# A change to a kernel

A Trainium2 kernel in raw Bass for eight cores. Each change is traced through the code before it is run; then its result is given, and at the end why.

## The inputs

From the reference program:

~~~python
D_MODEL = 1024
BATCH = 16
SEQ = 2048
DEPTH = 1
HEAD_DIM = 64
HEADS_PER_GROUP = 4
ATTN_GROUPS = ((128, 1), (512, 4), (2048, 16))
N_ATTN_HEADS = HEADS_PER_GROUP * len(ATTN_GROUPS)
ATTN_OUT_W = HEADS_PER_GROUP * HEAD_DIM
ROPE_DIM = HEAD_DIM // 4
ROPE_THETA = 500000.0
BLOCK = 128
SSM_CH_PER_GROUP = 16
SSM_GROUPS = 32
SSM_W = SSM_CH_PER_GROUP * SSM_GROUPS
SSM_STATE = 64
D_FF = -(-8 * D_MODEL // (3 * 256)) * 256
QKV_W = 3 * N_ATTN_HEADS * HEAD_DIM
GATE_W = 2 * D_MODEL
IN_W = QKV_W + SSM_W + GATE_W
RMS_EPS = 1e-6
NEG_INF = -1e30
def setup_inputs(seed: int = 0) -> dict:
    key = jax.random.key(seed)
    ks = jax.random.split(key, 24)
    f32 = jnp.float32
    nrm = lambda k, shape, scale: jax.random.normal(k, shape, f32) * scale
    x = jax.random.normal(ks[0], (BATCH, SEQ, D_MODEL), f32)
    norm_mix_g = 1.0 + nrm(ks[1], (DEPTH, D_MODEL), 0.05)
    w_in = nrm(ks[2], (DEPTH, D_MODEL, IN_W), D_MODEL ** -0.5)
    n_idx = jnp.arange(SSM_STATE, dtype=f32)
    ssm_a_re = -0.5 * jnp.exp(nrm(ks[3], (DEPTH, SSM_GROUPS, SSM_STATE), 0.05))
    ssm_a_im = math.pi * n_idx + nrm(ks[4], (DEPTH, SSM_GROUPS, SSM_STATE), 0.01)
    ssm_log_dt = jax.random.uniform(ks[5], (DEPTH, SSM_GROUPS), f32, math.log(1e-3), math.log(1e-1))
    ssm_b_re = nrm(ks[6], (DEPTH, SSM_GROUPS, SSM_STATE, SSM_CH_PER_GROUP), (2.0 * SSM_CH_PER_GROUP) ** -0.5)
    ssm_b_im = nrm(ks[7], (DEPTH, SSM_GROUPS, SSM_STATE, SSM_CH_PER_GROUP), (2.0 * SSM_CH_PER_GROUP) ** -0.5)
    ssm_c_re = nrm(ks[8], (DEPTH, SSM_GROUPS, SSM_CH_PER_GROUP, SSM_STATE), SSM_STATE ** -0.5)
    ssm_c_im = nrm(ks[9], (DEPTH, SSM_GROUPS, SSM_CH_PER_GROUP, SSM_STATE), SSM_STATE ** -0.5)
    ssm_d = nrm(ks[10], (DEPTH, SSM_GROUPS, SSM_CH_PER_GROUP), 1.0)
    w_glu = nrm(ks[11], (DEPTH, SSM_W, 2 * D_MODEL), SSM_W ** -0.5)
    w_attn_out = nrm(ks[12], (DEPTH, ATTN_OUT_W, D_MODEL), ATTN_OUT_W ** -0.5)
    w_out = nrm(ks[13], (DEPTH, D_MODEL, D_MODEL), D_MODEL ** -0.5)
    norm_ffn_g = 1.0 + nrm(ks[14], (DEPTH, D_MODEL), 0.05)
    w_ffn_gate = nrm(ks[15], (DEPTH, D_MODEL, D_FF), D_MODEL ** -0.5)
    w_ffn_up = nrm(ks[16], (DEPTH, D_MODEL, D_FF), D_MODEL ** -0.5)
    w_ffn_down = nrm(ks[17], (DEPTH, D_FF, D_MODEL), D_FF ** -0.5)
    norm_final_g = 1.0 + nrm(ks[18], (D_MODEL,), 0.05)
    return {"x": x, "norm_mix_g": norm_mix_g, "w_in": w_in,
            "ssm_a_re": ssm_a_re, "ssm_a_im": ssm_a_im, "ssm_log_dt": ssm_log_dt,
            "ssm_b_re": ssm_b_re, "ssm_b_im": ssm_b_im, "ssm_c_re": ssm_c_re,
            "ssm_c_im": ssm_c_im, "ssm_d": ssm_d, "w_glu": w_glu,
            "w_attn_out": w_attn_out, "w_out": w_out, "norm_ffn_g": norm_ffn_g,
            "w_ffn_gate": w_ffn_gate, "w_ffn_up": w_ffn_up, "w_ffn_down": w_ffn_down,
            "norm_final_g": norm_final_g}
~~~

## The kernel

This version passes the check below. Parts that the changes do not touch are left out, as marked.

~~~python
import math
from contextlib import ExitStack
import numpy as np
import ml_dtypes
import concourse.bass as bass
import concourse.mybir as mybir
from concourse.bass_utils import run_bass_kernel_spmd
F32 = mybir.dt.float32
BF16 = mybir.dt.bfloat16
AF = mybir.ActivationFunctionType
ALU = mybir.AluOpType
NCORES = 8
S = 2048
D = 1024
NSEQ = 2
DFF = 2816
NFC = DFF // 128
GROUPS = ((128, 1), (512, 4), (2048, 16))
MAGIC = 12582912.0
L = 16
NJ = L + 1
MAT_W = 5120
MAT_M3, MAT_M4, MAT_A, MAT_B = 1536, 2560, 3584, 4096
# ... lines 24 to 30 stand in the diff
class Signals:
    def __init__(self, nc, stack):
        self.nc, self.stack, self.made = nc, stack, {}
    def __getitem__(self, name):
        if name not in self.made:
            self.made[name] = self.stack.enter_context(self.nc.semaphore(name))
        return self.made[name]
def build_program():
    nc = bass.Bass("TRN2", target_bir_lowering=False)
    def din(name, shape, dt=F32):
        return nc.dram_tensor(name, list(shape), dt, kind="ExternalInput").ap()
    x = din("x", [NSEQ * S, D])
    wqkv = din("wqkv", [3, 128, 8 * 768])
    wu = din("wu", [128, 8 * 512])
    wdp = din("wdp", [4, 128, 26 * 256])
    wout = din("wout", [128, 8 * D])
    wgu = din("wgu", [11, 128, 16 * 256])
    wfd = din("wfd", [DFF, D])
    gains = din("gains", [3, D])
    s_lam = din("s_lam", [128, 96])
    s_b = din("s_b", [128, 2 * 512])
    s_c = din("s_c", [128, 2 * 512])
    s_d = din("s_d", [128, 128])
    c_cst = din("c_cst", [128, 8 + NJ])
    c_mrow = din("c_mrow", [128, 128])
    c_ident = din("c_ident", [128, 128], BF16)
    c_smask = din("c_smask", [128, 512], BF16)
    c_ropec = din("c_ropec", [128, 768])
    c_ropes = din("c_ropes", [128, 768])
    out = nc.dram_tensor("out", [NSEQ * S, D], F32, kind="ExternalOutput").ap()
# ... lines 61 to 65 left out
    with ExitStack() as top:
        top.enter_context(nc.allow_non_contiguous_dma(reason="strided token rows"))
        sg = Signals(nc, top)
# ... lines 69 to 73 left out
        identb = sb(top, "identb", [128, 128], BF16)
# ... lines 75 to 80 left out
        gain_at = -(-nc.sbuf_base // 32) * 32
        gain0 = sb(top, "gain0", [128, D], F32)
        r16 = sb(top, "r16", [128, 32], F32)
        ph = sb(top, "ph", [128, 32], F32)
        def small(name):
            return [sb(top, f"{name}{i}", [128, 1], F32) for i in range(2)]
        ss, rs = small("ss"), small("rs")
        fss, frs, oss, ors = small("fss"), small("frs"), small("oss"), small("ors")
        Z0 = -(-nc.sbuf_base // 1024) * 1024
        def at(name, kb, cols, dt=BF16):
            return nc.alloc_sbuf_tensor_at(name, [128, cols], dt, offset=Z0 + int(kb * 1024))
        h_fm = at("h_fm", 139, 8 * S)
        yact_fm = at("yact_fm", 171, 4 * S)
        attn_fm = at("attn_fm", 187, 2 * S)
        H3 = h_fm[:].rearrange("p (k t) -> p k t", k=8)
        AT3 = attn_fm[:].rearrange("p (j t) -> p j t", j=2)
        YA3 = yact_fm[:].rearrange("p (k t) -> p k t", k=4)
        xst = [at(f"xst{i}", kb, D, F32) for i, kb in enumerate((78, 82, 130, 134))]
        htm = [at(f"htm{i}", 86 + 2 * i, D) for i in range(2)]
        junk = at("junk", 90, D)
        wqs = [at(f"wg{i}", kb, 8 * 768) for i, kb in enumerate((92, 0))]
        W3s = [wqs[i][:].rearrange("p (k c) -> p k c", k=8) for i in (0, 1, 0)]
        vaug = [at(f"vaug{i}", 26 + 0.53125 * i, 260) for i in range(6)]
        qktm = [at(f"qktm{i}", 29.25 + i, 512) for i in range(3)]
        qkT = [at(f"qkT{i}", 32.25 + i, 512) for i in range(3)]
        prob = [at(f"prob{i}", 35.25 + 2 * i, 1024) for i in range(2)]
        probT = [at(f"probT{i}", 39.25 + 2 * i, 1024) for i in range(2)]
        ob = [at(f"ob{i}", 43.25 + 1.0625 * i, 264, F32) for i in range(4)]
        q8 = [at(f"q8{i}", 47.5 + 0.5 * i, 128, F32) for i in range(3)]
        rp = [[at(f"rp{i}_{k}", 49 + 0.5 * (2 * i + k), 128, F32) for k in range(2)] for i in range(3)]
# ... lines 111 to 117 stand in the diff
        den = at("den", 60.75, 4, F32)
        s_bs = at("s_bs", 68, 1024, F32)
        t5 = at("t5", 72, 512, F32)
        t6 = at("t6", 74, 512, F32)
        lam = at("lam", 76.5, 96, F32)
        dts, lrdt, tht, w1, w2, w3, nr, fre, fms = (at(n_, 76.875 + 0.125 * i, 32, F32)
                                                    for i, n_ in enumerate(("dts", "lrdt", "tht", "w1", "w2", "w3", "nr", "fre", "fms")))
        s_cs = at("s_cs", 104, 1024, F32)
        BX = at("BX", 108, 528, F32)
        BYs = at("BYs", 110.125, 512, F32)
        PR, PI, PRs, PIs, MAG, ANG, KT = (at(n_, 112.25 + 2.125 * i, NJ * 32, F32)
                                              for i, n_ in enumerate(("PR", "PI", "PRs", "PIs", "MAG", "ANG", "KT")))
        tq = at("tq", 120.75, 1024, F32)
        tr = at("tr", 124.75, 1024, F32)
        mrow = at("mrow", 138, 128, F32)
        s_ds = at("s_ds", 138.5, 128, F32)
        E = at("E", 12, 4 * NJ * 16, F32)
        te = at("te", 16.25, 4 * NJ * 16, F32)
        Qb = at("Qb", 20.5, 1024)
        KB = at("KB", 22.5, 256)
        MOa = [at(f"MOa{i}", kb, 1536) for i, kb in enumerate((187, 192))]
        MOb = [at(f"MOb{i}", kb, 1024) for i, kb in enumerate((190, 23))]
        tang = at("tang", 77, 2048, F32)
        tkk = at("tkk", 130, 2048, F32)
        wus = [at(f"wus{q_}", kb, 8 * 512) for q_, kb in enumerate((171, 77))]
        Y = at("Y", 61, 8192)
        U = at("U", 171, 8192)
        P1 = [at(f"P1{i}", 13 + i, 512) for i in range(2)]
        P2 = [at(f"P2{i}", 15 + i, 512) for i in range(2)]
        tab = [[at(f"tab{j}{k}", 17 + 4 * j + 2 * k, 512, F32) for k in range(2)] for j in range(2)]
        m1, m2, zz = (at(n_, 85 + 2 * i, 512, F32) for i, n_ in enumerate(("m1", "m2", "zz")))
        matg = [at(f"matg{i}", 117 + 3 * i, MAT_M3) for i in range(2)]
        maty = [at(f"maty{i}", 123 + 7 * i, MAT_W - MAT_M3) for i in range(2)]
        dpw = [at(f"dpw{i}", kb, 26 * 256) for i, kb in enumerate((104, 0, 117, 13))]
# ... lines 152 to 160 left out
        WGUt = [at(f"wgu{i}", kb, 16 * 256)
                for i, kb in enumerate((130, 104, 0, 117, 13, 139, 147, 155, 163, 171, 179))]
# ... lines 163 to 173 left out
        xr = [at(f"xr{i}", kb, D, F32) for i, kb in enumerate((72, 100))]
# ... lines 175 to 182 left out
        jv = cst[:, 8:8 + NJ].unsqueeze(2).to_broadcast([128, NJ, 32])
        def bc_j(t):
            return t[:].unsqueeze(1).to_broadcast([128, NJ, 32])
        def g16(ap):
            return ap.rearrange("p (g c) -> p g c", g=32)
        def bc16(ap):
            return ap.unsqueeze(2).to_broadcast([128, 32, 16])
        def powers(t, o, n):
            return t[:, 0:n * 32].rearrange("p (j g) -> p g j", g=32)[:, 4 * o:4 * o + 4, :].unsqueeze(3).to_broadcast([128, 4, n, 16])
        def chans(ap, o, n):
            return ap[:, 64 * o:64 * o + 64].rearrange("p (g c) -> p g c", g=4).unsqueeze(2).to_broadcast([128, 4, n, 16])
        def rope_part(t, gi, n):
            return t[:, gi * 256:(gi + n) * 256]
        def sp_setup_in(e):
# ... lines 197 to 199 left out
            e.dma_start(out=identb[:], in_=c_ident).then_inc(sg["ident_in"], 16)
# ... lines 201 to 279 left out
        def dve_table_step(e, ch, k):
            gs = slice(ch * 16, ch * 16 + 16)
            tv = tang[:].rearrange("p (g m) -> p g m", g=16)
            if k == 0:
# ... lines 284 to 287 left out
                e.tensor_tensor(out=tv, in0=ph[:, gs].unsqueeze(2).to_broadcast([128, 16, 128]),
                                in1=mrow[:].unsqueeze(1).to_broadcast([128, 16, 128]), op=ALU.mult).then_inc(sg["s_tstep"], 1)
# ... lines 290 to 338 left out
        def pe_mats_turn(e, o):
# ... lines 340 to 343 left out
            for i in range(8):
                ins = e.transpose(bfv(banks[6])[:, i * 128:(i + 1) * 128], Qb[:, i * 128:(i + 1) * 128], identb[:])
# ... lines 346 to 353 left out
        def act_mats_turn(e, o):
# ... lines 355 to 359 left out
            e.activation(out=m0[:, :, 0:128], in_=src, func=AF.Copy)
            e.activation(out=m0[:, :, 128:192], in_=src[:, :, 0:64], func=AF.Copy).then_inc(sg["s_m01"], 1)
        def act_mats_k(e, o):
# ... lines 363 to 365 left out
            e.activation(out=MOb[o % 2][:].rearrange("p (g n) -> p g n", g=4),
                         in_=E[:].rearrange("p (g n) -> p g n", g=4)[:, :, 16:272], func=AF.Copy).then_inc(sg["s_m3"], 1)
# ... lines 368 to 370 left out
            e.activation(out=KB[:, 16:256], in_=banks[6][:, 16:256], func=AF.Copy).then_inc(sg["s_kact"], 1)
# ... lines 372 to 401 left out
        for o_, s_ in enumerate(SETUP):
# ... lines 403 to 405 left out
        TURN_AT = {s_ + 3: o_ for o_, s_ in enumerate(SETUP)}
        K_AT = {s_ + 4: o_ for o_, s_ in enumerate(SETUP)}
        KDVE_AT = {s_ + 5: o_ for o_, s_ in enumerate(SETUP)}
        OUT_AT = {s_ + 4 - (o_ == 7): o_ for o_, s_ in enumerate(SETUP)}
        TOEP_AT = {s_ + 5 - (o_ == 7): o_ for o_, s_ in enumerate(SETUP)}
# ... lines 411 to 438 left out
        def pe_a(e, n):
# ... lines 440 to 442 left out
            for kc in range(8):
                ins = e.transpose(bfv(a_bank(n))[:, kc * 128:(kc + 1) * 128], htm[n % 2][:, kc * 128:(kc + 1) * 128], identb[:])
# ... lines 445 to 452 left out
        bAT = bfv(bPT).rearrange("p (h two i) -> p h two i", h=4, two=2)[:, :, 0, :]
        G1, G2 = 16, 32
        def tokv(ix, ap3):
            gi, dil, r_, n_, blk = BLOCKS[ix]
            return ap3.rearrange("p k (n i d) -> p k d n i", d=dil, i=128)[:, :, r_, n_, :]
        def fused(q, ix):
            return q == 1 or ix >= 16
        def att_rows(q, g, ix):
            gi, dil, r_, n_, blk = BLOCKS[ix]
            return att[g, q * S:(q + 1) * S, :].rearrange("(n i d) c -> d n i c", d=dil, i=128)[r_, n_]
        def heads(ap):
            return ap.rearrange("p (h e) -> p h e", h=4)
        def of_par(ap, par):
            return ap.rearrange("p (j par) -> p par j", par=2)[:, par, :]
# ... lines 467 to 469 left out
        for q_, first in enumerate((30, 26)):
# ... lines 471 to 476 left out
        T_TAIL = 2 * NBLK
# ... lines 478 to 498 left out
        def pe_c(e, q, t):
# ... lines 500 to 511 left out
            if t in UT_AT[q]:
# ... lines 513 to 519 left out
                for gl in range(4):
                    for k in range(2):
                        o_ = (gl * 2 + k) * 128
                        ins = e.transpose(bfv(t_bank(q, o))[:, o_:o_ + 128], YF[:, o * 4 + gl, k, :], identb[:])
# ... lines 524 to 568 left out
            if t in YT_AT[q]:
                ch = YT_AT[q][t]
                e.wait_ge(sg["c_gelu"], 2 * (q * 8 + 2 * ch + 2))
                for i in range(2):
                    for s_ in range(8):
                        ins = e.transpose(bfv(bC[i])[:, s_ * 128:(s_ + 1) * 128], Y4[:, i * 8 + s_, ch * 128:(ch + 1) * 128], identb[:])
                    ins.then_inc(sg["c_ytr"], 1)
        def act_c(e, q, t):
            if t in U_AT[q]:
# ... lines 578 to 582 left out
                e.activation(out=YI[:, :, L - 1 - i, :], in_=u_bank(q, i)[:, :].rearrange("p (g c) -> p g c", g=32), func=AF.Copy).then_inc(sg["c_u"], 1)
# ... lines 584 to 592 left out
            if t in YT_AT[q]:
                ch = YT_AT[q][t]
                e.wait_ge(sg["c_ytr"], q * 8 + ch * 2 + 2)
                e.activation(out=YA3[:, ch, :].rearrange("p (m s) -> p m s", s=L)[:, :, 8:16],
                             in_=bfv(bC[1]).rearrange("p (s m) -> p m s", s=8), func=AF.Copy).then_inc(sg["c_ycopyA"], 1)
        def dve_c(e, q, t):
            if t - 2 in GS_AT[q]:
# ... lines 600 to 604 left out
                for gl in range(4):
                    ms = slice(gl * 128, (gl + 1) * 128)
                    g = o * 4 + gl
                    ins = e.tensor_tensor_scan(out=zz[:, ms], data0=r16[:, g:g + 1].to_broadcast([128, 128]), data1=m1[:, ms],
# ... lines 609 to 631 left out
        def pool_c(e, q, t):
            if t - 2 in GS_AT[q]:
# ... lines 634 to 640 left out
                for k, P in enumerate((P1, P2)):
# ... lines 642 to 678 left out
        def pe_b(e, q):
            N0 = q * NBLK
            def proj(ix):
                n = N0 + ix
# ... lines 683 to 691 left out
                if ix >= 1:
                    e.wait_ge(sg["b_evac"], n)
                    e.wait_ge(sg["b_qkT"], N0 + max(ix - 1, 1))
# ... lines 695 to 697 left out
            def transp(ix):
                n = N0 + ix
                e.wait_ge(sg["b_rope"], n + 1)
                if ix >= 1:
                    e.wait_ge(sg["b_qkT"], n)
                    e.wait_ge(sg["b_evac"], N0 + min(ix + 2, NBLK))
                else:
                    e.wait_ge(sg["b_evac"], n + 1)
                for j in range(4):
                    ins = e.transpose(bT[:, j * 128:(j + 1) * 128], qktm[ix % 3][:, j * 128:(j + 1) * 128], identb[:])
                ins.then_inc(sg["b_tr"], 1)
            def scores(ix):
                n = N0 + ix
                kcur, kprev = qkT[ix % 3], qkT[(ix - 1) % 3]
                e.wait_ge(sg["b_qkT"], n + 1)
                lo = 0 if BLOCKS[ix][3] > 0 else 128
                for par in range(2):
                    if ix >= 1:
                        e.wait_ge(sg["b_exp"], 2 * (n - 1) + 1 + par)
                    if not fused(q, ix):
                        e.matmul(bS2[par][:, :].rearrange("p (j k) -> p j k", j=2)[:, :, lo:256], lhsT=identb[:],
                                 rhs=smask[:].rearrange("p (j k) -> p j k", j=2)[:, :, lo:256], start=True, stop=False)
                    pb = par * 64
                    for jj in range(2):
                        lhs = kcur[pb:pb + 64, jj * 128:(jj + 1) * 128]
                        ks = slice((2 + jj) * 128, (3 + jj) * 128)
                        if BLOCKS[ix][3] > 0:
                            e.matmul(bS2[par][:, jj * 256:jj * 256 + 128], lhsT=lhs, rhs=kprev[pb:pb + 64, ks], start=fused(q, ix), stop=fused(q, ix))
                        ins = e.matmul(bS2[par][:, jj * 256 + 128:jj * 256 + 256], lhsT=lhs, rhs=kcur[pb:pb + 64, ks], start=fused(q, ix), stop=fused(q, ix) or jj == 1)
                    ins.then_inc(sg["b_score"], 1)
            def pt(ix):
                n = N0 + ix
# ... lines 730 to 735 stand in the diff
                        ins = e.transpose(bfv(bPT)[:, c_:c_ + 128], prob[ix % 2][:, c_:c_ + 128], identb[:])
                ins.then_inc(sg["b_pt"], 1)
            def pv(ix):
                n = N0 + ix
                prev = BLOCKS[ix][3] > 0
                e.wait_ge(sg["b_ptcopy"], n + 1)
                if q == 1 and ix == 0:
                    e.wait_ge(sg["d_x1"], 32)
                if 1 <= ix <= G1:
                    e.wait_ge(sg["b_o"], q * 16 + ix)
                elif ix > G1:
                    e.wait_ge(sg["b_fold"], q * 32 + ix - G1)
                for h in range(4):
                    dst = bO65[:, h * 65:(h + 1) * 65]
                    vs = slice(h * 65, (h + 1) * 65)
                    if prev:
                        e.matmul(dst, lhsT=probT[ix % 2][:, 2 * h * 128:(2 * h + 1) * 128], rhs=vaug[(ix - 1) % 6][:, vs], start=True, stop=False)
# ... lines 753 to 765 stand in the diff
            for k_ in range(4):
                if q == 0:
                    pe_a(e, k_)
                if k_ == 1:
                    transp(0)
                if k_ < 3:
                    proj(k_)
            e.wait_ge(sg["smask_in"], 16 * (q + 1))
            for ix in range(NBLK):
                scores(ix)
                if ix + 1 < NBLK:
                    transp(ix + 1)
                if q == 0 and ix + 4 < 16:
                    pe_a(e, ix + 4)
                if q == 1 and ix < 4:
                    pe_a(e, LATE + ix)
                if q == 0 and ix in TURN_AT:
                    pe_mats_turn(e, TURN_AT[ix])
# ... lines 784 to 791 stand in the diff
                    proj(ix + 3)
# ... lines 793 to 805 stand in the diff
                n = N0 + ix
                k = ix % 3
                e.wait_ge(sg["b_pqk"], n + 1)
                if ix >= 3:
                    e.wait_ge(sg["b_tr"], n - 2)
                    e.wait_ge(sg["b_rope"], n - 2)
                e.activation(out=q8[k][:].rearrange("p (h e) -> p h e", h=8),
                             in_=bQK[:, :].rearrange("p (h e) -> p h e", h=8)[:, :, 0:16], func=AF.Copy)
                e.activation(out=qktm[k][:], in_=bQK[:, :], func=AF.Copy).then_inc(sg["b_qk"], 1)
                e.wait_ge(sg["b_proj"], n + 1)
                if ix < 6:
                    e.wait_ge(sg["b_vinit"], 6 * q + ix + 1)
                else:
                    e.wait_ge(sg["b_pv"], n - 4)
                e.activation(out=heads(vaug[ix % 6][:])[:, :, 0:64], in_=heads(bV), func=AF.Copy).then_inc(sg["b_evac"], 1)
            def softmax(ix):
                n = N0 + ix
                cols = slice(0, 256) if BLOCKS[ix][3] > 0 else slice(128, 256)
                if ix >= 2:
                    e.wait_ge(sg["b_pt"], n - 1)
                for par in range(2):
                    e.wait_ge(sg["b_negmax"], 2 * n + 1 + par)
                    for h in (par, par + 2):
                        ins = e.activation(out=prob[ix % 2][:, h * 256:(h + 1) * 256][:, cols], in_=bS2[par][:, (h // 2) * 256:(h // 2 + 1) * 256][:, cols],
                                           func=AF.Exp, scale=-1.0 if fused(q, ix) else 0.125, bias=ob[ix % 4][:, 260 + h:261 + h])
                    ins.then_inc(sg["b_exp"], 1)
            def weight(ix):
                k = q * 32 + ix - G1
                e.wait_ge(sg["b_dm"], k + 1)
                if ix >= G1 + 2:
                    e.wait_ge(sg["b_mult"], k - 1)
                e.activation(out=wst[ix % 2][:], in_=dm[ix % 2][:], func=AF.Exp).then_inc(sg["b_w"], 1)
            def o_copy(ix):
                e.wait_ge(sg["b_pv"], N0 + ix + 1)
                e.activation(out=ob[ix % 4][:, 0:260], in_=bO65, func=AF.Copy).then_inc(sg["b_o"], 1)
            def attn_copy(ix):
# ... lines 842 to 851 stand in the diff
                act_a(e, 1)
            for k_ in range(3):
                evac(k_)
                if q == 0:
                    act_a(e, k_ + 2)
            if q == 0:
                act_a(e, 5)
            for ix in range(NBLK):
                if 0 <= ix - 2 < G1:
                    o_copy(ix - 2)
                softmax(ix)
                if ix >= G1:
                    weight(ix)
                if 2 * ix in YT_AT[q]:
                    act_c(e, q, 2 * ix)
                if 2 * ix not in YT_AT[q]:
                    act_c(e, q, 2 * ix)
                if ix + 3 < NBLK:
                    evac(ix + 3)
                if q == 1 and ix < 2:
                    act_a(e, LATE + 2 + ix)
                if q == 0:
                    if ix + 6 < 16:
                        act_a(e, ix + 6)
                    if ix in TURN_AT:
                        act_mats_turn(e, TURN_AT[ix])
                    if ix in K_AT:
# ... lines 879 to 892 stand in the diff
                n = N0 + ix
                e.wait_ge(sg["b_tr"], n + 1)
                if ix >= 3:
                    e.wait_ge(sg["b_score"], 2 * (n - 1))
                e.tensor_copy(out=qkT[ix % 3][:], in_=bT).then_inc(sg["b_qkT"], 1)
            def maxima(ix):
                n = N0 + ix
                lo = 0 if BLOCKS[ix][3] > 0 else 128
                if 4 <= ix < G2 + 4:
                    e.wait_ge(sg[f"ob{ix % 4}_out"], 16 * (8 * q + ix // 4))
                elif ix >= G2 + 4:
                    e.wait_ge(sg["b_attm"], q * 16 + ix - G2 - 3)
                    e.wait_ge(sg["b_mult"], q * 32 + ix - G1 - 3)
                if ix >= G1:
                    e.wait_ge(sg[f"st{ix % 4}_in"], 16 * (8 * q + (ix - G1) // 4 + 1))
                if q == 1 and ix == 0:
                    e.wait_ge(sg["smask_in"], 32)
                for par in range(2):
                    if fused(q, ix):
                        e.wait_ge(sg["b_score"], 2 * n + par + 1)
                        for h in (par, par + 2):
                            seen = bS2[par][:, (h // 2) * 256 + lo:(h // 2) * 256 + 256]
                            first = 3.0e38 if ix < G1 else st[ix % 4][:, 260 + h:261 + h]
                            ins = e.tensor_tensor_reduce(out=seen, in0=seen, in1=smask[:, lo:256], scale=-0.125, scalar=first,
                                                         op0=ALU.add, op1=ALU.min, accum_out=ob[ix % 4][:, 260 + h:261 + h])
                        ins.then_inc(sg["b_negmax"], 1)
                        continue
                    top_, nb = of_par(mx[ix % 2][:], par), of_par(ob[ix % 4][:, 260:264], par)
                    e.wait_ge(sg["b_score"], 2 * n + par + 1)
                    e.tensor_reduce(out=top_, in_=bS2[par][:, :].rearrange("p (j k) -> p j k", j=2)[:, :, lo:256],
                                    axis=mybir.AxisListType.X, op=ALU.max).then_inc(sg["b_max"], 1)
                    e.wait_ge(sg["b_max"], 2 * ix + par + 1)
                    if ix < G1:
                        e.tensor_scalar(out=nb, in0=top_, scalar1=-0.125, scalar2=None, op0=ALU.mult).then_inc(sg["b_negmax"], 1)
                    else:
                        e.scalar_tensor_tensor(out=nb, in0=top_, scalar=-0.125, in1=of_par(st[ix % 4][:, 260:264], par),
                                               op0=ALU.mult, op1=ALU.min).then_inc(sg["b_negmax"], 1)
            def ptcopy(ix):
                n = N0 + ix
                e.wait_ge(sg["b_pt"], n + 1)
                if ix >= 2:
                    e.wait_ge(sg["b_pv"], n - 1)
                if BLOCKS[ix][3] > 0:
                    e.tensor_copy(out=probT[ix % 2][:], in_=bfv(bPT)).then_inc(sg["b_ptcopy"], 1)
                else:
                    e.tensor_copy(out=probT[ix % 2][:].rearrange("p (h two q) -> p h two q", h=4, two=2)[:, :, 1, :],
                                  in_=bfv(bPT).rearrange("p (h two q) -> p h two q", h=4, two=2)[:, :, 1, :]).then_inc(sg["b_ptcopy"], 1)
            def fold(ix):
                k = q * 32 + ix - G1
                e.wait_ge(sg["b_pv"], N0 + ix + 1)
                e.wait_ge(sg["b_mult"], k + 1)
                e.tensor_tensor(out=ob[ix % 4][:, 0:260], in0=bO65, in1=opr[ix % 2][:, 0:260], op=ALU.add).then_inc(sg["b_fold"], 1)
            def divide(ix):
                k = q * 16 + ix - G2
                O3 = heads(ob[ix % 4][:, 0:260])
# ... lines 948 to 956 stand in the diff
                e.wait_ge(sg["ident_in"], 32)
                for t in range(2):
                    dve_a(e, t)
                    dve_a_evac(e, t)
                dve_setup_b(e)
            qkcopy(0)
            if q == 0:
                for t in range(2, 4):
                    dve_a(e, t)
                    dve_a_evac(e, t)
                dve_a(e, 4)
            for ix in range(NBLK):
                if ix - 2 >= G1:
                    fold(ix - 2)
                maxima(ix)
                if ix - 2 >= G2:
                    divide(ix - 2)
                if ix + 1 < NBLK:
                    qkcopy(ix + 1)
                if ix >= 1:
                    ptcopy(ix - 1)
                dve_c(e, q, 2 * ix)
                if q == 1 and ix < 4:
                    dve_a_evac(e, LATE + ix)
                    if ix < 3:
                        dve_a(e, LATE + ix + 1)
                if q == 0:
                    if ix + 4 < 16:
                        dve_a_evac(e, ix + 4)
# ... lines 986 to 995 left out
            fold(NBLK - 2)
            ptcopy(NBLK - 1)
            divide(NBLK - 2)
            dve_c(e, q, T_TAIL)
            dve_c(e, q, T_TAIL + 1)
            fold(NBLK - 1)
            divide(NBLK - 1)
        def pool_b(e, q):
            N0 = q * NBLK
            def rope(ix):
                n = N0 + ix
                gi, dil, r_, n_, blk = BLOCKS[ix]
# ... lines 1008 to 1011 left out
                cc = ropec[:, tix:tix + 16].unsqueeze(1).to_broadcast([128, 8, 16])
                ss_lo = ropes[:, tix:tix + 8].unsqueeze(1).to_broadcast([128, 8, 8])
                ss_hi = ropes[:, tix + 8:tix + 16].unsqueeze(1).to_broadcast([128, 8, 8])
# ... lines 1015 to 1024 left out
            def carry(ix):
# ... lines 1026 to 1028 left out
                e.wait_ge(sg["b_negmax"], 2 * (N0 + ix) + 2)
# ... lines 1030 to 1035 left out
                e.tensor_tensor(out=heads(opr[p][:, 0:260]), in0=heads(st[ix % 4][:, 0:260]),
                                in1=wst[p][:].unsqueeze(2).to_broadcast([128, 4, 65]), op=ALU.mult).then_inc(sg["b_mult"], 1)
# ... lines 1038 to 1051 left out
            for ix in range(-3, NBLK):
                if ix >= G1:
                    carry(ix)
                if ix + 3 < NBLK:
# ... lines 1056 to 1072 left out
                if ix == 14:
                    e.wait_ge(sg["b_proj"], N0 + 16)
# ... lines 1075 to 1083 left out
                if ix == 40:
                    e.wait_ge(sg["b_proj"], N0 + 32)
# ... lines 1086 to 1090 left out
        def sp_b(e, q):
# ... lines 1092 to 1100 left out
            for ix in range(NBLK):
                if ix < G2:
# ... lines 1103 to 1108 left out
                if G1 <= k < NBLK:
                    gi, dil, r_, n_, blk = BLOCKS[k]
                    for j in range(4):
                        e.wait_ge(sg[f"ob{j}_out"], 16 * (8 * q + (n_ + 1 if gi == 1 else 4 + r_ % 4 + 1)))
                    if k >= G1 + 4:
                        e.wait_ge(sg["b_mult"], q * 32 + k - G1 - 3)
                    e.dma_start(out=st[k % 4][:], in_=att_rows(q, gi - 1, k)).then_inc(sg[f"st{k % 4}_in"], 16)
                if q == 0:
                    if ix + 11 < 16:
                        sp_a(e, ix + 11)
                    sp_setup_out(e, ix)
                if ix == (27, 6)[q]:
                    sp_c_first(e, q)
                if ix in C_FIRST[q]:
                    load, o = C_FIRST[q][ix]
                    load(e, q, o)
                    if load == sp_c_gs:
                        sp_c_tab(e, q, o)
                sp_c(e, q, ix)
        def sp_setup_out(e, ix):
            if ix in OUT_AT:
                sp_mats_out(e, OUT_AT[ix])
            if ix in TOEP_AT:
                sp_mats_toeplitz(e, TOEP_AT[ix])
            if ix in TOUT_AT:
                sp_tables(e, TOUT_AT[ix])
        bG0, bG1, bAD, bZA, bZB = banks[0], banks[1], banks[2], banks[3], banks[4]
        bO = [banks[5], banks[6]]
        if_next = [(tb, dc) for tb in (1, 2, 3) for dc in (1, 3, 5, 7)] + [(4, 0)]
        LATE = 28
        HOOKS = [{pos: 16 + k for k, pos in enumerate(if_next)},
                 {pos: k for k, pos in enumerate([(2, 1), (2, 3), (2, 5), (2, 7)])}]
        LATER = [{pos: 15 + k for k, pos in enumerate(if_next) if k >= 1},
                 {pos: k for k, pos in enumerate([(2, 3), (2, 5), (2, 7), (3, 1)])}]
        def pool_d(e, q):
            e.wait_ge(sg["c_y"], 16 * (q + 1))
# ... lines 1145 to 1151 stand in the diff
        def sp_d(e, q):
            front = sp_a if q == 0 else sp_f
            def load(tt):
                n = q * 16 + tt
                if tt >= 4:
                    e.wait_ge(sg[f"d_x1{tt % 4}_out"], 16 * (n // 4))
                e.dma_start(out=xres[tt % 4][:], in_=x[rows_of(n), :]).then_inc(sg[f"d_x{tt % 4}_in"], 16)
            e.wait_ge(sg["c_ytr"], 8 * (q + 1))
            for tt in range(4):
                load(tt)
            for tb in range(4):
                for dc in range(8):
                    if (tb, dc) in HOOKS[q]:
                        front(e, HOOKS[q][(tb, dc)])
                for i in range(4):
                    tt = tb * 4 + i
                    n = q * 16 + tt
                    if q == 0 and tb == 3:
                        front(e, LATE + i)
                    e.wait_ge(sg["d_x1"], 2 * (n + 1))
                    e.dma_start(out=x1buf[rows_of(n), :], in_=xres[tt % 4][:]).then_inc(sg[f"d_x1{tt % 4}_out"], 16)
                    if i >= 1 and tt + 3 < 16:
                        load(tt + 3)
                    if i == 3 and tt + 4 < 16:
                        load(tt + 4)
        def pe_d(e, q):
            later = pe_a if q == 0 else pe_f_tr
            for tb in range(4):
                tsl = slice(tb * 512, (tb + 1) * 512)
                for dc in range(8):
                    n = (q * 4 + tb) * 8 + dc
                    W = DP3[dc // 2]
                    cs = slice((dc % 2) * 128, (dc % 2 + 1) * 128)
                    if tb == 0 and dc % 2 == 0:
                        e.wait_ge(sg[f"dp{dc // 2}_in"], 16 * (q + 1))
                    if tb == 0 and dc == 0:
                        e.wait_ge(sg["b_evac"], (q + 1) * NBLK)
                        e.wait_ge(sg["b_qkT"], (q + 1) * NBLK)
                    if n >= 1:
                        e.wait_ge(sg["d_sigA"], n)
                    for kc in range(8):
                        ins = e.matmul(bG0[:, :], lhsT=W[:, kc, cs], rhs=H3[:, kc, tsl], start=kc == 0, stop=kc == 7)
                    ins.then_inc(sg["d_g0"], 1)
                    if n >= 1:
                        e.wait_ge(sg["d_sigB"], n)
                    for kc in range(8):
                        ins = e.matmul(bG1[:, :], lhsT=W[:, 8 + kc, cs], rhs=H3[:, kc, tsl], start=kc == 0, stop=kc == 7)
                    ins.then_inc(sg["d_g1"], 1)
# ... lines 1200 to 1206 stand in the diff
                        e.wait_ge(sg["d_mulA"], n)
                    for kc in range(2):
                        ins = e.matmul(bAD[:, :], lhsT=W[:, 24 + kc, cs], rhs=AT3[:, kc, tsl], start=kc == 0, stop=kc == 1)
                    ins.then_inc(sg["d_ad"], 1)
                    if n >= 1:
                        e.wait_ge(sg["d_mulE"], 2 * n - 1)
                    for kc in range(4):
                        ins = e.matmul(bZA[:, :], lhsT=W[:, 16 + kc, cs], rhs=YA3[:, kc, tsl], start=kc == 0, stop=kc == 3)
                    ins.then_inc(sg["d_za"], 1)
                    if n >= 1:
                        e.wait_ge(sg["d_sigE"], n)
                    for kc in range(4):
                        ins = e.matmul(bZB[:, :], lhsT=W[:, 20 + kc, cs], rhs=YA3[:, kc, tsl], start=kc == 0, stop=kc == 3)
                    ins.then_inc(sg["d_zb"], 1)
                    if (tb, dc) in LATER[q]:
                        later(e, LATER[q][(tb, dc)])
                if tb == 0:
                    e.wait_ge(sg["wos_in"], 16 * (q + 1))
                for i in range(4):
                    n = q * 16 + tb * 4 + i
                    if i == 0:
                        if n >= 1:
                            e.wait_ge(sg["d_x1"], 2 * n)
                        e.wait_ge(sg["d_mrg"], (q * 4 + tb + 1) * 8 - 1)
                        for half in range(2):
                            for kc in range(7):
                                e.matmul(bO[half][:, :], lhsT=MG3[:, kc, 0:128], rhs=WO3[:, kc, half * 512:(half + 1) * 512], start=kc == 0, stop=False)
                        e.wait_ge(sg["d_mrg"], (q * 4 + tb + 1) * 8)
                        for half in range(2):
# ... lines 1236 to 1302 left out
        for b_ in range(NB):
            nn_ = 4 * (b_ + 1)
            if b_ + 1 < NB:
                order += [nn_, nn_ + 1]
            for i_ in range(4):
                if b_ + 1 < NB and i_ + 2 < 4:
                    order.append(nn_ + i_ + 2)
                order.append(("o", 4 * b_ + i_))
        for k_, what in enumerate(order):
            fsq[what] = k_
        def load_wgu(e, i):
            e.dma_start(out=WGUt[i][:], in_=wgu[i]).then_inc(sg[f"wgu{i % 5}_in"], 16)
        def load_wd(e, c):
            e.dma_start(out=WDF[c][:], in_=wfd[c * 128:(c + 1) * 128, :]).then_inc(sg["wdf_in"], 16)
        def pool_f(e):
            load_wgu(e, 0)
            for dp in range(4):
                e.wait_ge(sg["d_zb"], 56 + 2 * dp + 2)
                load_wgu(e, 1 + dp)
            for i in range(5, 11):
                e.wait_ge(sg[f"wgu{i % 5}_in"], 16 * (i // 5))
                load_wgu(e, i)
            for c in range(12):
                load_wd(e, c)
            e.wait_ge(sg["d_o"], 64)
            for c in range(12, NFC):
                load_wd(e, c)
        def sp_f(e, n):
            e.wait_ge(sg[f"d_x1{n % 4}_out"], 16 * (n // 4 + 1))
            if n >= 2:
# ... lines 1333 to 1339 stand in the diff
            if k >= 1:
                e.wait_ge(sg["f_squared"], k)
            e.activation(out=junkf[:], in_=t[:], func=AF.Square, accum_out=acc_[:, 0:1]).then_inc(sg["f_squared"], 1)
            e.wait_ge(sg["f_squared"], k + 1)
        def act_f(e, n):
            e.wait_ge(sg[f"xf{n % 2}_in"], 16 * (n // 2 + 1))
            act_square(e, xf[n % 2], fss[n % 2], fsq[n])
            if n >= 2:
                e.wait_ge(sg["f_recip"], n - 1)
            e.activation(out=frs[n % 2][:, 0:1], in_=fss[n % 2][:, 0:1], func=AF.Sqrt, scale=1.0 / D, bias=EPS).then_inc(sg["f_root"], 1)
        def dve_f(e, n):
            p = n % 2
            if n == 0:
                e.wait_ge(sg["gains_in"], 32)
            e.wait_ge(sg["f_root"], n + 1)
            e.reciprocal(out=frs[p][:, 0:1], in_=frs[p][:, 0:1]).then_inc(sg["f_recip"], 1)
            e.wait_ge(sg["f_recip"], n + 1)
            if n >= 2:
                e.wait_ge(sg["f_tr"], n - 1)
            e.scalar_tensor_tensor(out=h2tm[p][:], in0=xf[p][:], scalar=frs[p][:, 0:1], in1=gain1[:], op0=ALU.mult, op1=ALU.mult).then_inc(sg["f_normed"], 1)
        def pe_f_tr(e, n):
            e.wait_ge(sg["f_normed"], n + 1)
            if n >= 1:
                e.wait_ge(sg["f_evac"], n)
            for kc in range(8):
                ins = e.transpose(bfv(banks[7])[:, kc * 128:(kc + 1) * 128], h2tm[n % 2][:, kc * 128:(kc + 1) * 128], identb[:])
            ins.then_inc(sg["f_tr"], 1)
        def act_f_evac(e, n):
            i = n % 4
            e.wait_ge(sg["f_tr"], n + 1)
            e.activation(out=H2[:, :, i * 128:(i + 1) * 128], in_=bfv(banks[7]).rearrange("p (k t) -> p k t", k=8), func=AF.Copy).then_inc(sg["f_evac"], 1)
# ... lines 1371 to 1538 left out
def _host_consts():
# ... lines 1540 to 1550 left out
    for gi, (_, dil) in enumerate(GROUPS):
        nb = (S // dil) // 128
        for r_ in range(dil):
            for n_ in range(nb):
                blk = r_ * nb + n_
                pos = (r_ + dil * (128 * n_ + i)).astype(np.float32)
# ... lines 1557 to 1617 left out
~~~

## The check

Each version is built for the chip and then run in the instruction-level simulator with its race detector on. The run must end, and the outputs must be finite and agree with the reference within bounds. A version can fail by a data race, a semaphore race, a deadlock, NaN or inf, wrong values, a read of memory that it has not written, or a refusal by the build. The simulator fills memory that was never written with NaN and refuses most reads of bytes that still belong to an earlier tile. The race detector takes semaphore waits and drains, with what follows from them, as order. Queue order serves between TensorE's matmuls and transposes, except in the row-tile case below; on another engine it does not order a compute instruction's write after an earlier compute instruction's read, whatever the distance. It also counts as data races, when nothing orders them, two engines on one PSUM bank and 32-partition quadrant, reads included; two matmuls from different row tiles of one tiling mode into one bank and quadrant; and two Pool instructions in which different Q7 cores both read or both write the same 16 partitions, the cores being counted from each operand's start partition. A wait on an engine's compute instruction covers its earlier compute instructions. Most reads of SBUF or PSUM bytes last written under another tensor's name are refused, padding included.

## Change 1, to the kernel above

~~~diff
--- before.py
+++ after.py
@@ -24,7 +24,7 @@
 BLOCKS = []
 for _gi, (_w, _dil) in enumerate(GROUPS):
     _nb = (S // _dil) // 128
-    for _r in sorted(range(_dil), key=lambda r: (r % 4, r) if _dil == 16 else r):
+    for _r in sorted(range(_dil), key=lambda r: (r % 4 // 2, r // 4, r % 2) if _dil == 16 else (r, 0, 0)):
         for _n in range(_nb):
             BLOCKS.append((_gi, _dil, _r, _n, _r * _nb + _n))
 NBLK = len(BLOCKS)
@@ -111,7 +111,7 @@
         smask = at("smask", 52, 512)
         st = [at(f"st{i}", 53 + 1.0625 * i, 264, F32) for i in range(4)]
         opr = [at(f"opr{i}", 57.25 + 1.0625 * i, 264, F32) for i in range(2)]
-        attm = [at(f"attm{i}", 59.375 + 0.5 * i, 256) for i in range(2)]
+        attm = [at(f"attm{i}", kb, 256) for i, kb in enumerate((59.375, 59.875, 52.5))]
         mx = [at(f"mx{i}", 60.375 + 0.0625 * i, 4, F32) for i in range(2)]
         dm = [at(f"dm{i}", 60.5 + 0.0625 * i, 4, F32) for i in range(2)]
         wst = [at(f"wst{i}", 60.625 + 0.0625 * i, 4, F32) for i in range(2)]
@@ -730,6 +730,8 @@
                 e.wait_ge(sg["b_exp"], 2 * n + 2)
                 if ix >= 1:
                     e.wait_ge(sg["b_ptcopy"], n)
+                if ix >= G2 + 4:
+                    e.wait_ge(sg["b_attn"], q * 8 + (ix - G2 - 4) // 2 + 1)
                 for h in range(4):
                     for half in ((0, 1) if BLOCKS[ix][3] > 0 else (1,)):
                         c_ = (2 * h + half) * 128
@@ -753,13 +755,14 @@
                     ins = e.matmul(dst, lhsT=probT[ix % 2][:, (2 * h + 1) * 128:(2 * h + 2) * 128], rhs=vaug[ix % 6][:, vs], start=not prev, stop=True)
                 ins.then_inc(sg["b_pv"], 1)
             def attn_tr(ix):
-                k = q * 16 + ix - G2
-                e.wait_ge(sg["b_attm"], k + 1)
-                e.wait_ge(sg["b_ptcopy"], N0 + min(ix + 2, NBLK))
+                k = (q * 16 + ix - G2) // 2
+                e.wait_ge(sg["b_attm"], 2 * k + 2)
+                e.wait_ge(sg["b_ptcopy"], N0 + min(ix + 3, NBLK))
                 if ix > G2:
                     e.wait_ge(sg["b_attn"], k)
-                for j in range(2):
-                    ins = e.transpose(bAT[:, j, :], attm[ix % 2][:, j * 128:(j + 1) * 128], identb[:])
+                for par in range(2):
+                    for j in range(2):
+                        ins = e.transpose(bAT[:, 2 * par + j, :], attm[(ix + par) % 3][:, j * 128:(j + 1) * 128], identb[:])
                 ins.then_inc(sg["b_attr"], 1)
             if q == 0:
                 e.wait_ge(sg["ident_in"], 32)
@@ -784,8 +787,8 @@
                 if q == 0 and ix in K_AT:
                     pe_mats_k(e, K_AT[ix])
                 pe_c(e, q, 2 * ix)
-                if ix - 3 >= G2:
-                    attn_tr(ix - 3)
+                if ix - 4 >= G2 and ix % 2 == 0:
+                    attn_tr(ix - 4)
                 if ix >= 1:
                     pt(ix - 1)
                 if ix + 3 < NBLK:
@@ -793,13 +796,12 @@
                 pe_c(e, q, 2 * ix + 1)
                 if ix >= 1:
                     pv(ix - 1)
-            attn_tr(NBLK - 3)
+            attn_tr(NBLK - 4)
             pt(NBLK - 1)
             pe_c(e, q, T_TAIL)
             pv(NBLK - 1)
             pe_c(e, q, T_TAIL + 1)
             attn_tr(NBLK - 2)
-            attn_tr(NBLK - 1)
         def act_b(e, q):
             N0 = q * NBLK
             def evac(ix):
@@ -842,10 +844,10 @@
                 r_ = BLOCKS[ix][2]
                 if q == 0 and ix == G2:
                     e.wait_ge(sg["s_mats_out"], 8 * 64)
-                e.wait_ge(sg["b_attr"], q * 16 + ix - G2 + 1)
-                e.wait_ge(sg["b_ptcopy"], N0 + min(ix + 3, NBLK))
-                e.activation(out=AT3.rearrange("p j (i d) -> p j d i", d=16)[:, :, r_, :],
-                             in_=bAT[:, 0:2, :], func=AF.Copy).then_inc(sg["b_attn"], 1)
+                e.wait_ge(sg["b_attr"], q * 8 + (ix - G2) // 2 + 1)
+                e.wait_ge(sg["b_ptcopy"], N0 + min(ix + 4, NBLK))
+                e.activation(out=AT3.rearrange("p j (i d) -> p j i d", d=16)[:, :, :, r_:r_ + 2],
+                             in_=bAT.rearrange("p (d j) i -> p j i d", d=2), func=AF.Copy).then_inc(sg["b_attn"], 1)
             if q == 0:
                 act_setup_powers(e)
                 act_a(e, 0)
@@ -879,14 +881,13 @@
                         act_mats_k(e, K_AT[ix])
                     if ix in TFUNC_AT:
                         act_tables(e, TFUNC_AT[ix])
-                if ix - 3 >= G2:
-                    attn_copy(ix - 3)
+                if ix - 4 >= G2 and ix % 2 == 0:
+                    attn_copy(ix - 4)
                 act_c(e, q, 2 * ix + 1)
-            attn_copy(NBLK - 3)
+            attn_copy(NBLK - 4)
             act_c(e, q, T_TAIL)
             act_c(e, q, T_TAIL + 1)
             attn_copy(NBLK - 2)
-            attn_copy(NBLK - 1)
         def dve_b(e, q):
             N0 = q * NBLK
             def qkcopy(ix):
@@ -948,9 +949,9 @@
                 e.wait_ge(sg["b_fold"], q * 32 + ix - G1 + 1)
                 e.reciprocal(out=den[:], in_=O3[:, :, 64]).then_inc(sg["b_den"], 1)
                 e.wait_ge(sg["b_den"], k + 1)
-                if ix >= G2 + 2:
-                    e.wait_ge(sg["b_attr"], k - 1)
-                e.tensor_tensor(out=heads(attm[ix % 2][:]), in0=O3[:, :, 0:64], in1=den[:].unsqueeze(2).to_broadcast([128, 4, 64]),
+                if ix >= G2 + 3:
+                    e.wait_ge(sg["b_attr"], q * 8 + (ix - G2 - 3) // 2 + 1)
+                e.tensor_tensor(out=heads(attm[ix % 3][:]), in0=O3[:, :, 0:64], in1=den[:].unsqueeze(2).to_broadcast([128, 4, 64]),
                                 op=ALU.mult).then_inc(sg["b_attm"], 1)
             if q == 0:
                 dve_setup_powers(e)
@@ -1145,7 +1146,7 @@
             if q == 0:
                 for dp in (2, 3):
                     load_dp(e, dp)
-            e.wait_ge(sg["b_attn"], 16 * (q + 1))
+            e.wait_ge(sg["b_attn"], 8 * (q + 1))
             e.dma_start(out=wos[:], in_=wout).then_inc(sg["wos_in"], 16)
         def load_dp(e, dp):
             e.dma_start(out=dpw[dp][:], in_=wdp[dp]).then_inc(sg[f"dp{dp}_in"], 16)
@@ -1200,7 +1201,7 @@
                     if tb == 0 and dc == 0:
                         e.wait_ge(sg["b_exp"], 2 * (q + 1) * NBLK)
                         e.wait_ge(sg["b_ptcopy"], (q + 1) * NBLK)
-                        e.wait_ge(sg["b_attn"], 16 * (q + 1))
+                        e.wait_ge(sg["b_attn"], 8 * (q + 1))
                         e.wait_ge(sg["c_ycopyD"], 4 * (q + 1))
                         e.wait_ge(sg["c_ycopyA"], 4 * (q + 1))
                     if n >= 1:
@@ -1333,7 +1334,7 @@
                 e.wait_ge(sg["f_normed"], n - 1)
             e.dma_start(out=xf[n % 2][:], in_=x1buf[rows_of(n), :]).then_inc(sg[f"xf{n % 2}_in"], 16)
         def sp_gains(e):
-            e.wait_ge(sg["b_attn"], 32)
+            e.wait_ge(sg["b_attn"], 16)
             e.dma_start(out=gain1[:], in_=gains[1:2, :].partition_broadcast(128)).then_inc(sg["gains_in"], 16)
             e.dma_start(out=gain2[:], in_=gains[2:3, :].partition_broadcast(128)).then_inc(sg["gains_in"], 16)
         def act_square(e, t, acc_, k):
~~~

### Trace

**Step 1. Hunks in order.**
- Line 24: the order of `r` for dilation 16 becomes `(r % 4 // 2, r // 4, r % 2)`.
- Line 111: `attm` goes from two buffers to three, the third at 52.5 KB.
- `pt`: new wait on `b_attn` from block 36.
- `attn_tr`: transposes two blocks per call, counts halved, `attm[(ix + par) % 3]`, four slots of `bAT`.
- PE loop and tail: `attn_tr(ix - 4)` on even `ix`; tail calls `attn_tr(44)` and `attn_tr(46)`.
- `attn_copy`: halved `b_attr` count, `b_ptcopy` one later, writes columns `r_:r_ + 2`.
- ACT loop and tail: same pairing.
- `divide`: `attm[ix % 3]`, new `b_attr` wait.
- `pool_d`, `pe_d`, `sp_gains`: `b_attn` constants halved.

**Step 2. Does the block order give adjacent pairs?** For dilation 16 the keys sort `r` as 0,1,4,5,8,9,12,13,2,3,6,7,10,11,14,15. NBLK is 48, G2 is 32, so ix 32/33 hold r 0/1, ix 40/41 hold 2/3, ix 46/47 hold 14/15. Every even ix has an even `r_` and its successor has `r_ + 1`. The other groups get `(r, 0, 0)`, their natural order.

**Step 3. Does the new order break the `st` loads?** For group 2, `sp_b` waits for `4 + r_ % 4 + 1` stores of every `ob{j}`. Residue r mod 16 needs group-1 blocks of residue r % 4, which are ix 16 + 4(r % 4) + n, n = 0..3, one per `ob` slot. That wait follows `r_`, not ix. r = 1 at ix 33 needs blocks 20–23; r = 3 at ix 41 needs 28–31. Both sets are stored well before their users. The rope column index `tix` is in lines left out.

**Step 4. Is 52.5 KB free?** `smask` is 512 bf16, 1024 bytes: 52 to 53 KB. `attm[2]` is 512 bytes, 52.5 to 53 KB, over mask columns 256–511. Who reads those? Only the matmul under `if not fused(q, ix)`, `rhs=smask[:]`, hence q = 0 and ix < 16. The fused reader takes `smask[:, lo:256]`, ending at 52.5 KB exactly. The first `attm[2]` write is `divide(32)`, since 32 % 3 = 2; DVE has by then waited on `b_score` for far later blocks, and that covers the earlier PE reads. So q = 0 is ordered, and no mask byte is read after `attm` took it.

In q = 1 the mask is loaded again (`smask_in` reaches 32). DVE waits for 32 in `maxima(0)`, so the reload precedes that pass's `attm[2]` writes. No q = 1 block reads columns 256–511. The reload against q = 0's last read, in `attn_tr(46)`: its line is left out. If SP issues it in `sp_b`, then `sp_d` of q = 0 has waited on `d_x1` to 32, which lies behind PE's matmuls issued after that transpose. Phase-D tensors with hidden addresses may also cover this byte range; the printed `wos` load waits for all of `b_attn`.

**Step 5. `attm` reuse.** `divide(35)` writes slot 2, last holding block 32, and waits `b_attr >= 8q + 1`, the pair 32/33. `divide(36)` writes slot 0 (block 33), same value. `divide(37)` writes slot 1 (block 34) and waits 8q + 2, pair 34/35. `divide(46)`: 11 // 2 + 1 = 6, pair 42/43; slot 1 held 43. `divide(47)`: 7, pair 44/45; slot 2 held 44. The first three divides fill distinct slots. In q = 1, D of q = 0 lies between.
Producer side: `attn_tr(32)` waits `b_attm >= 16q + 2`; `attn_tr(46)` waits 16q + 16. Both halves of the pair are written.

**Step 6. Bank of `bPT`.** `bAT` is the four half-0 slots of `bPT`. From ix 32 on, `BLOCKS[ix][3]` is 0, so `pt` writes and `ptcopy` reads only half 1; data do not mix. The bank itself is shared by PE, DVE and ACT, and the Trainium skill's PSUM page counts any two engines on one bank and quadrant as a collision, reads included.

First trip, PE ix = 36: `attn_tr(32)` waits `b_ptcopy >= N0 + 35`, so `ptcopy(34)` is done; `pt(34)` was the last `pt` issued. Then `pt(35)` runs without the new wait. Can ACT read during it? `attn_copy(32)` waits `b_ptcopy >= N0 + 36`, so both `pt(35)` and `ptcopy(35)` have finished. `pt(36)` waits `b_attn >= 8q + 1`, which is that copy.

Middle, PE ix = 38: `attn_tr(34)` waits `b_ptcopy` N0 + 37 and `b_attn` 8q + 1; `pt(37)` needs only 8q + 1; `attn_copy(34)` waits N0 + 38; `pt(38)` waits 8q + 2.

Last: `pt(46)` waits 8q + 6, copies 32 to 42. In the tail `attn_tr(44)` waits N0 + 47, `pt(47)` waits 8q + 6, and `attn_copy(44)` waits N0 + 48. `attn_tr(46)` waits `b_attn >= 8q + 7`, which is `attn_copy(44)`, and `attn_copy(46)` waits `b_attr >= 8q + 8`. No two engines meet in the bank.

**Step 7. A cycle?** `attn_tr(32)` at PE ix 36 needs `divide(33)`, DVE ix 35, which needs `fold(33)` and so `pv(33)`, PE ix 34. `attn_copy(32)` at ACT ix 36 needs `ptcopy(35)`, DVE ix 36, behind `divide(34)`, which has no `b_attr` wait, and `qkcopy(37)`, whose `transp(37)` PE issued earlier in ix 36. `pt(36)` at PE ix 37 needs that copy; `scores(37)` before it needs `softmax(36)`, which ACT issued before the copy. `divide(37)` at DVE ix 39 needs `attn_tr(34)` at PE ix 38, which needs `divide(35)` at DVE ix 37 and `ptcopy(36)`, also ix 37. Tail: `attn_tr(44)` needs `divide(45)`, DVE ix 47; `attn_tr(46)` needs `divide(47)`, behind `pv(47)`, already issued. Every edge points back in time.

**Step 8. Operands and values of the wide copy.** The output is [128, 2, 128, 2] with steps 2048, 16, 1. The input `"p (d j) i -> p j i d"` has the same shape, steps 256, 1, 512: three free dims, fitting the four-dimensional pattern. Slot `2 * par + j` maps d to par, and d = par goes to column `r_ + par`, matching step 2. ScalarE may read bf16 PSUM at element alignment. Each transpose writes 128 contiguous bf16 from a 4-byte boundary, so pairs land in place.

**Step 9. Counts.** `b_attn` now totals 8 per sequence, 16 in all. `pool_d` and `pe_d` use `8 * (q + 1)`, `sp_gains` uses 16. `maxima` still counts `b_attm` per block, which `divide` still increments per block. No printed wait keeps the old scale; a wait in the left-out lines cannot be judged.

**Step 10. Forecast.** Nothing printed fails. The riskiest new access is `attm[2]` over the upper half of `smask`, closed by `in1=smask[:, lo:256]` together with `if not fused(q, ix)`. Next is ACT's read of the shared bank, closed by the `b_ptcopy` wait of `min(ix + 4, NBLK)` and the new `b_attn` wait in `pt`. What stays open is left-out lines only. A pass is expected.

Verdict before the run: it passes the check (chance of passing: 87 in 100).

### Result

The version passed the check. It also gave the right result on a Trainium2 chip.

## Why change 1 passed

A near version failed with a data race:

~~~text
PsumBankConflict: PSUM bank conflict (core 0): PE WRITE(bank4) and the earlier Activation READ(bank4) both use PSUM bank 4, partitions 0-31, and nothing orders them: the earlier instruction is Activation instruction #419 and engine PE is only synchronized with Activation instructions through #418.
Prior Instruction I-18280 : ACT Activation out=[dt.bfloat16@attn_fm_45_set:[[4096, 128], [16, 256], [1, 2]]] in=[dt.bfloat16@bank4_set:[[1024, 128], [256, 2], [1, 128], [512, 2]], 0, 1, 0] func=ActivationFunctionType.Copy  update:S[b_attn]++1
[cut]
~~~

From that version to this one:

~~~diff
--- before.py
+++ after.py
@@ -731,4 +731,6 @@
                 if ix >= 1:
                     e.wait_ge(sg["b_ptcopy"], n)
+                if ix >= G2 + 4:
+                    e.wait_ge(sg["b_attn"], q * 8 + (ix - G2 - 4) // 2 + 1)
                 for h in range(4):
                     for half in ((0, 1) if BLOCKS[ix][3] > 0 else (1,)):
~~~

`attn_tr` and `pt` both write `bPT`'s bank and ScalarE reads it in `attn_copy`. The deciding rule, in the task's checker rules and on the PSUM page, is that two engines on one bank and quadrant collide, reads included; different columns do not help.

`attn_copy(32)` starts after `b_ptcopy` reaches N0 + 36, so `pt(35)` is over. The next PE write is `pt(36)`, at PE ix 37, an odd trip with no `attn_tr`. Its older waits do not cover the copy: `b_exp` covers `softmax(36)`, which ACT issued earlier in ix 36; `b_ptcopy` covers `ptcopy(35)`, which the copy itself waits for; and `transp(38)` reaches only `evac(39)`, the ACT work just before the copy. The added `e.wait_ge(sg["b_attn"], q * 8 + (ix - G2 - 4) // 2 + 1)` asks for 8q + 1, the copy itself.

The near version lacks just that wait. Its message names a PE write after an Activation read of bank 4 into `attn_fm`, with PE synchronized through #418 and the copy being #419: one instruction short, as computed. The PE instruction is cut, but the two versions differ only in the wait inside `pt`, so the unordered write is a `pt` write; by the waits above, `pt(36)` is the first one left open. Even trips were covered, because `attn_tr` waits on `b_attn` before the following `pt`.

The trace in hindsight. The forecast was right. Step 6 decided it: it found `bPT`'s bank shared by PE, DVE and ACT and closed `pt(36)` with the new `b_attn` wait of 8q + 1; its counts for `pt(37)`, `pt(38)`, `pt(46)` and `pt(47)` (8q + 1, + 2, + 6, + 6) recount correctly. Step 10 ranked the `attm[2]` overlay first and this bank second, while the near version broke at the bank.

Step 3 left the rope column index open, step 4 the second `smask` load and hidden phase-D buffers, and step 9 any unprinted count. The pass settles these for the simulator, and the stated chip result was right too.

To carry over. When one copy out of a shared PSUM bank is made to serve two blocks, check on every trip, odd ones included, that the next TensorE write to that bank waits for the copy itself and not merely for ScalarE work issued just before it.
